# A change to a kernel

A Trainium2 kernel in raw Bass. Each change is traced through the code before it is run; then its result is given, and at the end why.

## The inputs

From the reference program:

~~~python
D_MODEL = 1024
BATCH = 1
SEQ = 256
DEPTH = 2
N_A_LAYERS = DEPTH // 2
N_B_LAYERS = DEPTH - N_A_LAYERS
N_DENSE = (DEPTH + 1) // 2
N_MOE = DEPTH // 2
DN_HEADS = 8
DN_DK = 128
DN_DV = 128
DN_CONV = 4
DN_CHUNK = 64
SW_Q_HEADS = 16
SW_KV_HEADS = 4
SW_HEAD_DIM = 64
SW_WINDOW = 128
SW_BLOCK = 128
D_FF = 2816
N_EXPERTS = 8
TOP_K = 2
D_EXPERT = 2816
DEEP_ALPHA = (2 * DEPTH) ** 0.25
DEEP_BETA = (8 * DEPTH) ** -0.25
LN_EPS = 1e-5
RMS_EPS = 1e-6
kernel_name = "yoco_deltanet_swa_sink_alibi_moe_deepnorm"
_drawn_inputs = setup_inputs
def setup_inputs(seed: int = 0) -> dict:
    key = jax.random.key(seed)
    ks = jax.random.split(key, 20)
    f32 = jnp.float32
    D = D_MODEL
    def nrm(k, shape, scale):
        return jax.random.normal(k, shape, f32) * scale
    dn_in_width = 2 * DN_HEADS * DN_DK + 2 * DN_HEADS * DN_DV + 2 * DN_HEADS
    dt = jnp.exp(jax.random.uniform(ks[3], (N_A_LAYERS, DN_HEADS), f32,
                                    math_log(1e-3), math_log(1e-1)))
    dt_bias = dt + jnp.log(-jnp.expm1(-dt))
    n_kv = SW_KV_HEADS * SW_HEAD_DIM
    w_k = nrm(ks[7], (D, n_kv), D ** -0.5)
    w_v = nrm(ks[8], (D, n_kv), D ** -0.5 * DEEP_BETA)
    return {
        "x": jax.random.normal(ks[0], (BATCH, SEQ, D), f32),
        "dn_w_in": nrm(ks[1], (N_A_LAYERS, D, dn_in_width), D ** -0.5),
        "dn_conv_w": nrm(ks[2], (N_A_LAYERS, DN_CONV, 2 * DN_HEADS * DN_DK + DN_HEADS * DN_DV), DN_CONV ** -0.5),
        "dn_a_log": jnp.log(jax.random.uniform(ks[4], (N_A_LAYERS, DN_HEADS), f32, 1.0, 16.0)),
        "dn_dt_bias": dt_bias,
        "dn_norm_w": 1.0 + nrm(ks[5], (N_A_LAYERS, DN_DV), 0.02),
        "dn_w_out": nrm(ks[6], (N_A_LAYERS, DN_HEADS * DN_DV, D), (DN_HEADS * DN_DV) ** -0.5 * DEEP_BETA),
        "w_kv_shared": jnp.concatenate([w_k, w_v], axis=1),
        "sw_w_q": nrm(ks[9], (N_B_LAYERS, D, SW_Q_HEADS * SW_HEAD_DIM), D ** -0.5),
        "sw_sinks": nrm(ks[10], (N_B_LAYERS, SW_Q_HEADS), 1.0),
        "sw_w_out": nrm(ks[11], (N_B_LAYERS, SW_Q_HEADS * SW_HEAD_DIM, D), (SW_Q_HEADS * SW_HEAD_DIM) ** -0.5 * DEEP_BETA),
        "ffn_w_gu": nrm(ks[12], (N_DENSE, D, 2 * D_FF), D ** -0.5),
        "ffn_w_down": nrm(ks[13], (N_DENSE, D_FF, D), D_FF ** -0.5 * DEEP_BETA),
        "moe_w_router": nrm(ks[14], (N_MOE, D, N_EXPERTS), D ** -0.5),
        "moe_w_gu": nrm(ks[15], (N_MOE, N_EXPERTS, D, 2 * D_EXPERT), D ** -0.5),
        "moe_w_down": nrm(ks[16], (N_MOE, N_EXPERTS, D_EXPERT, D), D_EXPERT ** -0.5 * DEEP_BETA),
        "ln_g": 1.0 + nrm(ks[17], (DEPTH, 2, D), 0.02),
        "ln_b": nrm(ks[18], (DEPTH, 2, D), 0.02),
    }
def setup_inputs(seed=0):
    import zlib
    import numpy as np
    out = dict(_drawn_inputs(seed))
    spreads = {}
    factors = {'dn_norm_w': 8.0, 'sw_sinks': 4.658}
    for name, (base, spread) in spreads.items():
        noise = np.random.default_rng([zlib.crc32(name.encode()), seed]).standard_normal(out[name].shape)
        drawn = base * np.exp(spread * noise) if base else spread * noise
        out[name] = __import__('jax').numpy.asarray(drawn.astype(out[name].dtype))
    for name, factor in factors.items():
        out[name] = (out[name] * factor).astype(out[name].dtype)
    return out
~~~

## The kernel

This version passes the check below. Parts that the changes do not touch are left out, as marked.

~~~python
from contextlib import ExitStack
import concourse.bass as bass
from concourse import mybir
ALU = mybir.AluOpType
ACT = mybir.ActivationFunctionType
AX = mybir.AxisListType
F32 = mybir.dt.float32
F32R = mybir.dt.float32r
U32 = mybir.dt.uint32
I32 = mybir.dt.int32
P = 128
BIG = 1.0e30
# ... lines 13 to 15 left out
AHEAD = 3
def trunk(nc, x_in, w_in, conv_w, a_log, dt_bias, norm_w, w_out, w_kv, w_q, sinks, w_o, w_gu, w_down,
          w_router, moe_gu, moe_down, ln_g, ln_b, out):
    _, T, D = x_in.shape
    NB = T // P
    KD = D // P
# ... lines 22 to 31 left out
    E = w_router.shape[2]
# ... lines 33 to 40 left out
    U_Q = U_KV + 2
    U_O = U_Q + 4
# ... lines 43 to 52 left out
    with ctx:
        def sb(name, shape, dt=F32, where=None):
            return (where or ctx).enter_context(nc.sbuf_tensor(name, shape, dt))
        def sem(name):
            return ctx.enter_context(nc.semaphore(name))
# ... lines 58 to 64 left out
        ones = sb("ones", [P, P])
# ... lines 66 to 70 left out
        lnmu32 = sb("lnmu32", [P, NB])
        lnve = sb("lnve", [P, NB])
        lnrs = sb("lnrs", [P, NB])
        ps = ctx.enter_context(nc.psum_tensor("ps", [P, 8, 512], F32))
# ... lines 75 to 108 left out
        xT_both = sb("xT_both", [P, KD, 2, T], F32R)
        xT_hi, xT_lo = xT_both[:, :, 0, :], xT_both[:, :, 1, :]
        with ExitStack() as a:
            out_hi = sb("out_hi", [P, KD, T], F32R, where=a)
            out_lo = sb("out_lo", [P, KD, T], F32R, where=a)
# ... lines 114 to 120 left out
        with ExitStack() as a:
            kT2 = sb("kT2", [P, HKV, 2, T], where=a)
            vB = sb("vB", [P, NB, HKV * HD], where=a)
            qT = sb("qT", [P, KD, T], where=a)
# ... lines 125 to 127 left out
            oT_hi = sb("oT_hi", [P, KD, T], F32R, where=a)
            oT_lo = sb("oT_lo", [P, KD, T], F32R, where=a)
# ... lines 130 to 136 left out
        xg_hi = sb("xg_hi", [P, KD, P], F32R)
        xg_lo = sb("xg_lo", [P, KD, P], F32R)
# ... lines 139 to 148 left out
        xTf = sb("xTf", [P, KD, T])
# ... lines 150 to 153 left out
        stored = sb("stored", [P, 2, NB, E])
        rowno = sb("rowno", [P, 3, NB * E])
        prow = sb("prow", [P, 6, NB, E])
        psum_row = sb("psum_row", [P, 6, NB, 1])
# ... lines 158 to 160 left out
        wr = sb("wr", [P, KD, E])
        before = sb("before", [P, E, E])
        beaten = sb("beaten", [P, NB * E, 2 * E])
        tied = sb("tied", [P, NB * E, E])
        lgs = sb("lgs", [P, NB, E])
        rank = sb("rank", [P, NB, E])
        pick = sb("pick", [P, 2, NB, E])
        top = sb("top", [P, 2, NB, E])
        m12 = sb("m12", [P, 2, NB, 1])
        sel = sb("sel", [P, NB, E])
        gw = sb("gw", [P, NB, 4])
        place = sb("place", [P, NB, E])
# ... lines 173 to 178 stand in the diff
        x_here, small_here, bcast_here = sem("x_here"), sem("small_here"), sem("bcast_here")
        ln_here, sink_here = sem("ln_here"), sem("sink_here")
        consts = sem("consts")
        turned, turn_hi, turn_lo = sem("turned"), sem("turn_hi"), sem("turn_lo")
        ln_mean, ln_square, ln_var, ln_rstd, ln_done = sem("ln_mean"), sem("ln_square"), sem("ln_var"), sem("ln_rstd"), [sem(f"ln_done{b}") for b in range(NB)]
# ... lines 184 to 197 left out
        o_mm, o_sq, o_ms, o_rms, o_done = (sem(f"o_{n}") for n in ("mm", "sq", "ms", "rms", "done"))
# ... lines 199 to 201 left out
        kB_act, kB_dve, vB_here, qB_here = sem("kB_act"), sem("kB_dve"), sem("vB_here"), sem("qB_here")
        sc_mm, sc_max, sc_exp, sc_prob = sem("sc_mm"), sem("sc_max"), sem("sc_exp"), sem("sc_prob")
# ... lines 204 to 209 stand in the diff
        gathered, xg_turned, xg_hi_here, xg_here = (sem(n) for n in ("gathered", "xg_turned", "xg_hi_here", "xg_here"))
        silu_here, act_here, ff_turned, h_hi, h_here = (sem(n) for n in ("silu_here", "act_here", "ff_turned", "h_hi", "h_here"))
# ... lines 212 to 217 left out
        dve_chain, act_chain, pool_chain = sem("dve_chain"), sem("act_chain"), sem("pool_chain")
# ... lines 219 to 235 left out
        fin = xTf[:, :, :].rearrange("p (b k) t -> p b (k t)", b=NB)
# ... lines 237 to 239 left out
        def xT_part(buf, s):
            return buf[:, 4 * (s % 2):4 * (s % 2) + 4, (s // 2) * P:(s // 2) * P + P]
        @block.sync
        def _(sp_):
# ... lines 244 to 256 left out
            for u in range(QKV // 2):
                load(U_QKV + u, 0, qkv_v[u], "p (k n) -> p k n", k=KD)
# ... lines 259 to 262 left out
            for c in range(FC):
                for t in range(2):
                    load(U_GU + 2 * c + t, 0, gu_v[t * FC + c], "p (k n) -> p k n", k=KD)
            for u in range(FC):
                load(U_DOWN + u, 0, down_v[u], "p (k n) -> p k n", k=2)
            for u in range(2):
                load(U_KV + u, 0, kv_v[u], "p (k n) -> p k n", k=KD)
            for u in range(4):
                load(U_Q + u, 0, q_v[u], "p (k n) -> p k n", k=KD)
            for u in range(4):
                load(U_O + u, 0, o_v[u], "p (k n) -> p k n", k=2)
# ... lines 274 to 296 left out
            def store(i):
                for b in range(NB):
                    sp_.wait_ge(ln_done[b], i + 1)
                    sp_.dma_start(out[0].rearrange("(b p) d -> b p d", p=P)[b], fin[:, b, :]).then_inc(out_done, 16)
            store(3)
            full = sp_.value_load(cint[0:1, 0:1], min_val=0, max_val=T)
# ... lines 303 to 309 left out
        def _(pool):
            n = [0]
            def link(ins):
                n[0] += 1
                ins.then_inc(pool_chain, 1)
            def settle():
                pool.wait_ge(pool_chain, n[0])
# ... lines 317 to 327 left out
            def load_ln(layer, i):
                pool.dma_start(lng[:, :], ln_g[layer, i].partition_broadcast(P)).then_inc(ln_here, 16)
                pool.dma_start(lnb[:, :], ln_b[layer, i].partition_broadcast(P)).then_inc(ln_here, 16)
            link(pool.memset(mhalf[:, :], -0.5))
            link(pool.memset(ones[:, :], 1.0))
# ... lines 333 to 336 left out
            settle()
# ... lines 338 to 349 left out
            settle()
# ... lines 351 to 355 left out
            for gr in range(4):
                s = slice(4 * gr, 4 * gr + 4)
                link(pool.tensor_tensor(Tm[:, s, :], Nm[:, s, :], tri_incl[:, :].unsqueeze(1).to_broadcast([P, 4, P]),
                                        ALU.mult))
            settle()
            for gr in range(4):
                s = slice(4 * gr, 4 * gr + 4)
                pool.tensor_tensor(Nm[:, s, :], Nm[:, s, :],
                                   nbeta[:, gr // 2, 4 * (gr % 2):4 * (gr % 2) + 4].unsqueeze(2).to_broadcast([P, 4, P]),
# ... lines 365 to 368 left out
            for c, s in ((0, egl), (1, eg)):
                pool.tensor_tensor(kt[:, c, :, :], kt[:, c, :, :],
                                   s[:, :].unsqueeze(2).to_broadcast([P, H, P]), ALU.mult).then_inc(kscaled, 1)
# ... lines 372 to 380 left out
            for b in range(NB):
                v = zn[:, b, :].rearrange("p (h d) -> p h d", h=H)
                pool.tensor_tensor(v, v, nw[:, :].unsqueeze(1).to_broadcast([P, H, P]), ALU.mult).then_inc(zn_done, 1)
# ... lines 384 to 386 left out
            def norm(i):
                for b in range(NB):
                    pool.wait_ge(ln_var, 2 * i + b + 1)
                    rsqrt(lnrs[:, b:b + 1], lnve[:, b:b + 1]).then_inc(ln_rstd, 1)
                if i < 3:
                    pool.wait_ge(ln_done[0], i + 1)
                    pool.wait_ge(ln_done[1], i + 1)
                    load_ln((i + 1) // 2, (i + 1) % 2)
            norm(0)
# ... lines 396 to 398 left out
            link(pool.memset(xTf[:, 0:4, :], 0.0))
            settle()
            zeros = xTf[:, 0:4, :].rearrange("p k t -> p (k t)").unsqueeze(1)
            pool.dma_start(xe.rearrange("(r s) d -> s r d", s=P), zeros.to_broadcast([P, 2 * E, D])).then_inc(xe_clear, 16)
            pool.dma_start(ys_v[1].rearrange("e s d -> s e d"), zeros.to_broadcast([P, E, D])).then_inc(ys_clear, 16)
            pool.dma_start(ys[NO_ROW - 2 * P:NO_ROW - P, :], xTf[:, 0:4, :].rearrange("p k t -> p (k t)")).then_inc(ys_clear, 16)
            pool.dma_start(ys[NO_ROW:NO_ROW + P, :], xTf[:, 0:4, :].rearrange("p k t -> p (k t)")).then_inc(ys_clear, 16)
            link(pool.memset(last_place[:, :], float(P)))
# ... lines 407 to 412 stand in the diff
            link(pool.memset(kT2[64:128, :, 0, :], 0.0))
            link(pool.memset(kT2[0:64, :, 1, :], 0.0))
            settle()
            pool.dma_start(sk[:, :], sinks[0].partition_broadcast(P)).then_inc(sink_here, 16)
            for c, (base, op) in enumerate(((0, ALU.is_ge), (P, ALU.is_gt), (0, ALU.is_ge))):
# ... lines 418 to 420 left out
                    select(d, ALU.is_gt, BIG, 0, [[1, P]], -1)
                else:
# ... lines 423 to 428 stand in the diff
            for b in range(NB):
                for i in range(2):
# ... lines 431 to 453 left out
            norm(3)
            full = pool.value_load(cint[0:1, 0:1], min_val=0, max_val=T)
            with pool.If(full > P):
                gathers(1)
                norm(4)
# ... lines 459 to 467 left out
        def _(act):
# ... lines 469 to 477 left out
            def turn(i, groups=range(4)):
                for s in groups:
                    act.wait_ge(turned, 4 * i + s + 1)
                    copy(xT_part(out_hi if i == 1 else xT_hi, s), ps[:, 4 + s, :].rearrange("p (k t) -> p k t", k=4)).then_inc(turn_hi, 1)
            def deviation(i, b, bank):
                act.wait_ge(ln_mean, 2 * i + b + 1)
                act.activation(ps[:, bank + 2 * b:bank + 2 * b + 2, :].rearrange("p b n -> p (b n)"), x[:, b, :], ACT.Square,
                               scale=1.0 / 32, bias=lnmu32[:, b:b + 1], accum_out=lnvr[:, b:b + 1]).then_inc(ln_square, 1)
                act.wait_ge(ln_square, 2 * i + b + 1)
                act.activation(lnve[:, b:b + 1], lnvr[:, b:b + 1], ACT.Copy, bias=1e-5).then_inc(ln_var, 1)
# ... lines 488 to 566 left out
            def identity(gr):
                act.wait_ge(kq_decayed, gr + 1)
                copy(Tm[:, 4 * gr:4 * gr + 4, :], ident[:, :].unsqueeze(1).to_broadcast([P, 4, P])).then_inc(inv_id, 1)
# ... lines 570 to 613 left out
            def take_part(c, t):
# ... lines 615 to 618 left out
                bank = 4 * (c % 2) + 2 * t
                copy(part[:, t, :].rearrange("p (m t) -> p m t", m=2), ps[:, bank:bank + 2, T:2 * T]).then_inc(ffn_part, 1)
# ... lines 621 to 632 left out
            deviation(1, 0, 0)
            cut_hi(U_DOWN + FC - 2 + AHEAD)
            deviation(1, 1, 0)
# ... lines 636 to 680 left out
            cut_hi(U_O + 0 + AHEAD)
# ... lines 682 to 686 left out
            cut_hi(U_O + 1 + AHEAD)
            deviation(2, 0, 4)
            cut_hi(U_O + 2 + AHEAD)
            def xT_copy(i):
                act.wait_ge(turned, 16 + i + 1)
# ... lines 692 to 699 stand in the diff
                def round_xg(s):
                    for i in range(2):
# ... lines 702 to 707 left out
                def turn_of(it, last):
                    for b in range(2):
                        s = E * p + b + 2 * it
                        for l in range(PER_E):
                            j = base + PER_E * b + l
                            if not (last and PER_E * b + l + AHEAD >= PER_IT):
                                cut_hi(j + AHEAD, it)
# ... lines 715 to 721 stand in the diff
                                c, t, a = chunk_unit(l)
                                if c == CHUNKS - 1 and a == 1:
# ... lines 724 to 747 left out
                if p == 0:
                    act.wait_ge(w2_arg, 1)
                    act.activation(gw[:, :, 1:2], gw[:, :, 0:1], ACT.Exp).then_inc(w2_here, 1)
# ... lines 751 to 759 left out
            full = act.value_load(cint[0:1, 0:1], min_val=0, max_val=T)
# ... lines 761 to 766 left out
            for b in range(NB):
                deviation(3, b, 4)
            with act.If(full > P):
                experts(1)
                for b in range(NB):
                    deviation(4, b, 4)
        @block.vector
        def _(dve):
            n = [0]
            def link(ins):
                n[0] += 1
                ins.then_inc(dve_chain, 1)
            def settle():
                dve.wait_ge(dve_chain, n[0])
            def step(ins):
                link(ins)
                settle()
            def cut_lo(j, it=0):
                dve.wait_ge(hi_ready, j + 1 + PER_IT * it)
                dve.tensor_tensor(slot(lo, j), slot(raw, j), slot(hi, j).bitcast(F32), ALU.subtract).then_inc(lo_ready, 1)
            def used(j, it=0):
                dve.wait_ge(unit_used, j + 1 + PER_IT * it)
            def turn(i, groups=range(4)):
                for s in groups:
# ... lines 791 to 797 stand in the diff
                    if bank is not None:
                        if b == 0:
                            dve.wait_ge(block0_done, i + 1)
                        else:
                            used(last)
                        step(dve.scalar_tensor_tensor(out=x[:, b, :], in0=x[:, b, :], scalar=ALPHA, in1=pair(bank, b),
                                                      op0=ALU.mult, op1=ALU.add, accum_out=lnsum[:, b:b + 1]))
                    dve.tensor_scalar(lnmu32[:, b:b + 1], lnsum[:, b:b + 1], -1.0 / (32 * D), None, ALU.mult).then_inc(ln_mean, 1)
                    step(dve.tensor_scalar(lnmu[:, b:b + 1], lnsum[:, b:b + 1], 1.0 / D, None, ALU.mult))
                def centre(b):
                    if b == 0:
                        dve.wait_ge(ln_here, 32 * min(i + 1, 4))
                    link(dve.scalar_tensor_tensor(out=pair(bank or 0, b), in0=x[:, b, :], scalar=lnmu[:, b:b + 1], in1=lng[:, :],
                                                  op0=ALU.subtract, op1=ALU.mult))
                def finish(b):
                    settle()
                    dve.wait_ge(ln_rstd, 2 * i + b + 1)
                    dve.scalar_tensor_tensor(out=x[:, b, :] if i < 3 else fin[:, b, :], in0=pair(bank or 0, b), scalar=lnrs[:, b:b + 1], in1=lnb[:, :],
                                             op0=ALU.mult, op1=ALU.add).then_inc(ln_done[b], 1)
                if bank is None:
                    for b in range(NB):
                        if b and between:
                            between()
                        if summed:
                            summed(b)
                        mean(b)
                    centre(0)
                    centre(1)
                    finish(0)
                else:
                    mean(0)
# ... lines 829 to 834 stand in the diff
                return v.unsqueeze(2).to_broadcast([P, v.shape[1], width])
            dve.sem_inc(conv_step, 12)
# ... lines 837 to 839 left out
            dve.tensor_tensor(wab_lo[:, :, :], wab[:, :, :], wab_hi[:, :, :].bitcast(F32), ALU.subtract).then_inc(ab_cut, 1)
# ... lines 841 to 843 left out
            dve.tensor_tensor(lo[:, 0, half[0]], raw[:, 0, half[0]], hi[:, 0, half[0]].bitcast(F32), ALU.subtract).then_inc(first_lo, 1)
            dve.wait_ge(hi_ready, 1)
            dve.tensor_tensor(lo[:, 0, half[1]], raw[:, 0, half[1]], hi[:, 0, half[1]].bitcast(F32), ALU.subtract).then_inc(lo_ready, 1)
            cut_lo(1)
            cut_lo(2)
            dve.wait_ge(cw_here, 1)
            def project(u):
                for d in range(1, TAPS):
                    for m in range(2):
# ... lines 853 to 858 left out
                        dve.scalar_tensor_tensor(out=conv[:, t, d:T], in0=ps[:, t % 4, 0:T - d], scalar=cw[:, w:w + 1],
                                                 in1=conv[:, t, d:T], op0=ALU.mult, op1=ALU.add).then_inc(conv_step, 1)
                cut_lo(U_QKV + u + AHEAD)
# ... lines 862 to 866 left out
            step(dve.tensor_copy(ab[:, :, :], ps[:, 7, 0:4 * H].rearrange("p (b n) -> p b n", b=NB)))
            dve.wait_ge(bcast_here, 48)
            step(dve.tensor_tensor(sp[1][:, :, :], ab[:, :, H:2 * H], dtb[:, :].unsqueeze(1).to_broadcast([P, NB, H]), ALU.add))
# ... lines 870 to 873 left out
            link(dve.tensor_scalar(sp[0][:, :, :], sp[0][:, :, :], 1.0, None, ALU.add))
            dve.tensor_scalar(sp[4][:, :, :], sp[3][:, :, :], 1.0, None, ALU.add).then_inc(g_dve, 1)
            settle()
            step(dve.reciprocal(beta[:, :, :], sp[0][:, :, :]))
            link(dve.tensor_scalar(nbeta[:, :, :], beta[:, :, :], -1.0, None, ALU.mult))
            dve.wait_ge(g_dve, 2)
            link(dve.scalar_tensor_tensor(out=sp[3][:, :, :], in0=sp[4][:, :, :], scalar=-1.0, in1=sp[3][:, :, :],
                                          op0=ALU.add, op1=ALU.subtract))
            step(dve.reciprocal(sp[2][:, :, :], sp[4][:, :, :]))
            step(dve.tensor_tensor(sp[3][:, :, :], sp[3][:, :, :], sp[2][:, :, :], ALU.mult))
            project(3)
            dve.wait_ge(g_act, 4)
            step(dve.tensor_tensor(sp[5][:, :, :], sp[5][:, :, :], sp[3][:, :, :], ALU.subtract))
            step(dve.scalar_tensor_tensor(out=sp[1][:, :, :], in0=sp[1][:, :, :], scalar=0.0, in1=sp[5][:, :, :],
                                          op0=ALU.max, op1=ALU.add))
            dve.scalar_tensor_tensor(out=g[:, :, :], in0=sp[1][:, :, :], scalar=-1.0,
                                     in1=ea[:, :].unsqueeze(1).to_broadcast([P, NB, H]),
# ... lines 891 to 894 left out
            step(dve.tensor_copy(G[:, :, :], ps[:, 6, 0:2 * H].rearrange("p (b h) -> p b h", b=NB)))
            dve.tensor_tensor(sp[0][:, 0, :], ps[:, 6, 2 * H:3 * H], G[:, 0, :], ALU.subtract).then_inc(g_dve, 1)
            project(6)
            for gr in range(4):
                s = slice(4 * gr, 4 * gr + 4)
                dve.wait_ge(g_pe, 2 + gr)
                dve.tensor_tensor(Nm[:, s, :], ps[:, 4 + gr, :].rearrange("p (h c) -> p h c", h=4),
                                  over(G[:, gr // 2, 4 * (gr % 2):4 * (gr % 2) + 4]), ALU.subtract).then_inc(gdiff, 1)
# ... lines 903 to 916 left out
            dve.tensor_scalar(ss[:, 1, :, :], ss[:, 1, :, :], 1e-6, None, ALU.add).then_inc(ss_here, 1)
# ... lines 918 to 969 left out
            cut_lo(U_Z + 3 + AHEAD)
            def mean_square(gr):
# ... lines 972 to 974 left out
                dve.scalar_tensor_tensor(out=ms[:, s], in0=ms[:, s], scalar=1.0 / DK, in1=ss[:, 0, hs, b],
                                         op0=ALU.mult, op1=ALU.add).then_inc(o_ms, 1)
# ... lines 977 to 996 left out
            for u in range(2):
                cut_lo(U_OUT + u + AHEAD)
            norm(0, 0, U_OUT + 3)
            turn(2)
            for u in range(2, 4):
                cut_lo(U_OUT + u + AHEAD)
            def ffn_rest(c):
                dve.wait_ge(ffn_hi, c + 1)
                s = slice(2 * c, 2 * c + 2)
                dve.tensor_tensor(hT_lo[:, s, :], hf[:, c % 2, :].rearrange("p (m t) -> p m t", m=2),
                                  hT_hi[:, s, :].bitcast(F32), ALU.subtract).then_inc(ffn_lo, 1)
            def add_part(c, t):
# ... lines 1009 to 1013 left out
                bank = 4 * (c % 2) + 2 * t
                dve.tensor_tensor(whole[:, t, :].rearrange("p (m t) -> p m t", m=2), ps[:, bank:bank + 2, 0:T],
                                  part[:, t, :].rearrange("p (m t) -> p m t", m=2), ALU.add).then_inc(ffn_sum, 1)
            for c in range(FC):
                cut_lo(U_GU + 2 * c + AHEAD)
# ... lines 1019 to 1021 left out
                cut_lo(U_GU + 2 * c + 1 + AHEAD)
# ... lines 1023 to 1029 left out
            for u in range(FC - 2):
                cut_lo(U_DOWN + u + AHEAD)
            norm(1, 4, U_DOWN + FC - 1)
            turn(3)
            for u in range(FC - 2, FC):
                cut_lo(U_DOWN + u + AHEAD)
            cut_lo(U_KV + AHEAD)
            used(U_KV)
            for m in range(2):
                dve.tensor_copy(kT2[0:64, 2 * m + 1, 0, :], ps[64:128, m, 0:T]).then_inc(kB_dve, 1)
                dve.tensor_copy(kT2[64:128, 2 * m + 1, 1, :], ps[64:128, m, 0:T]).then_inc(kB_dve, 1)
# ... lines 1041 to 1046 stand in the diff
                st = gi % 2
                dve.wait_ge(sc_mm, gi + 1)
                if gi >= 3:
                    dve.wait_ge(pt_mm, 3 * (gi - 2))
                for i in range(GQ):
                    slope = 2.0 ** (-8.0 * (GQ * gi + i + 1) / HQ)
                    dve.scalar_tensor_tensor(out=sS[:, gi % 3, i, 0:P], in0=dist[:, 0:P], scalar=-slope,
                                             in1=ps[:, 0, i * P:(i + 1) * P], op0=ALU.mult, op1=ALU.add)
                    last = dve.scalar_tensor_tensor(out=sS[:, gi % 3, i, P:3 * P], in0=dist[:, P:3 * P], scalar=-slope,
                                                    in1=ps[:, 1 + i // 2, (i % 2) * T:(i % 2) * T + T],
                                                    op0=ALU.mult, op1=ALU.add)
                last.then_inc(sc_bias, 1)
                dve.wait_ge(sc_bias, gi + 1)
                link(dve.tensor_reduce(smax[:, st, 0, :], sS[:, gi % 3, :, 0:P], AX.X, ALU.max))
                step(dve.tensor_reduce(smax[:, st, 1, :], sS[:, gi % 3, :, P:3 * P], AX.X, ALU.max))
                skb = sk[:, GQ * gi:GQ * gi + GQ].unsqueeze(1).to_broadcast([P, NB, GQ])
                step(dve.tensor_tensor(smax[:, st, :, :], smax[:, st, :, :], skb, ALU.max))
                link(dve.tensor_scalar(nmax[:, st, :, :], smax[:, st, :, :], -1.0, None, ALU.mult))
                dve.tensor_tensor(ske[:, st, :, :], skb, smax[:, st, :, :], ALU.subtract).then_inc(sc_max, 1)
            def probs(gi):
                st = gi % 2
                dve.wait_ge(sc_exp, gi + 1)
                step(dve.tensor_tensor(ssum[:, st, :, :], ssum[:, st, :, :], ske[:, st, :, :], ALU.add))
                step(dve.reciprocal(sinv[:, st, :, :], ssum[:, st, :, :]))
# ... lines 1071 to 1073 left out
            def attended(gi):
                dve.wait_ge(pv_hi, gi + 1)
                s = slice(2 * gi, 2 * gi + 2)
                dve.tensor_tensor(oT_lo[:, s, :], ps[:, 6, :].rearrange("p (k t) -> p k t", k=2),
                                  oT_hi[:, s, :].bitcast(F32), ALU.subtract).then_inc(pv_lo, 1)
            scores(0)
            cut_lo(U_Q + 0 + AHEAD)
# ... lines 1081 to 1085 left out
            cut_lo(U_Q + 1 + AHEAD)
            scores(3)
            attended(1)
            cut_lo(U_Q + 2 + AHEAD)
            probs(2)
            cut_lo(U_Q + 3 + AHEAD)
            cut_lo(U_O + 0 + AHEAD)
            probs(3)
# ... lines 1094 to 1102 stand in the diff
            own = lgs[:, :, :].unsqueeze(3).to_broadcast([P, NB, E, E])
# ... lines 1104 to 1111 stand in the diff
            step(dve.tensor_tensor(by_block(beaten[:, :, E:2 * E]), by_block(tied[:, :, :]),
                                   before[:, :, :].unsqueeze(1).to_broadcast([P, NB, E, E]), ALU.mult))
            step(dve.tensor_reduce(rank[:, :, :], by_block(beaten[:, :, :]), AX.X, ALU.add))
# ... lines 1115 to 1117 left out
            step(dve.tensor_tensor(place[:, :, :], ps[:, 5, 0:NB * E].rearrange("p (b e) -> p b e", b=NB), sel[:, :, :], ALU.mult))
            for b in range(NB):
                last = dve.tensor_scalar(oneh[:, b, :], iota[:, :], place[:, b, 0:1], None, ALU.is_equal)
            last.then_inc(oneh_here, 1)
            cut_lo(U_O + 2 + AHEAD)
# ... lines 1123 to 1162 stand in the diff
                    for i in range(2):
                        dve.wait_ge(xg_hi_here, 2 * s + i + 1)
                        dve.tensor_tensor(xg_lo[:, 4 * i:4 * i + 4, :], ps[:, 6 + i, :].rearrange("p (k s) -> p k s", k=4),
                                          xg_hi[:, 4 * i:4 * i + 4, :].bitcast(F32), ALU.subtract).then_inc(xg_here, 1)
                def rest_h(s, c):
                    dve.wait_ge(h_hi, CHUNKS * s + c + 1)
                    n_ = 4 if c < CHUNKS - 1 else 2
                    dve.tensor_tensor(hE_lo[:, 4 * c:4 * c + n_, :], ps[:, 6 + c % 2, 0:n_ * P].rearrange("p (m s) -> p m s", m=n_),
                                      hE_hi[:, 4 * c:4 * c + n_, :].bitcast(F32), ALU.subtract).then_inc(h_here, 1)
                def turn_of(it, last):
                    for b in range(2):
                        s = E * p + b + 2 * it
                        for l in range(PER_E):
                            j = base + PER_E * b + l
                            if l < GU_E:
# ... lines 1178 to 1183 left out
                                elif c < CHUNKS - 1 and t == 1 and a == 1:
                                    used(j, it)
                                    dve.wait_ge(silu_here, CHUNKS * s + c + 1)
                                    dve.tensor_tensor(actE[:, c % 2, :], sgE[:, c % 2, :], ps[:, 2 * (c % 2) + 1, :],
# ... lines 1188 to 1193 stand in the diff
                                add_picked(1, 0)
                                add_picked(1, 1)
# ... lines 1196 to 1205 left out
                if p:
                    for l in range(AHEAD):
                        cut_lo(base + l)
# ... lines 1209 to 1218 left out
            def add_picked(b, i):
                dve.wait_ge(picked_here[b], 32)
                dve.wait_ge(x_scaled, 1)
                step(dve.scalar_tensor_tensor(out=x[:, b, :], in0=picked[:, b, i, :], scalar=gw[:, b, 2 + i:3 + i],
                                              in1=x[:, b, :], op0=ALU.mult, op1=ALU.add))
            experts(0)
            full = dve.value_load(cint[0:1, 0:1], min_val=0, max_val=T)
            for i in range(2):
                dve.wait_ge(y_hi_here, i + 1)
                last = dve.tensor_tensor(y_lo[:, i, :], ps[:, 4 + i, :], y_hi[:, i, :].bitcast(F32), ALU.subtract)
# ... lines 1229 to 1231 left out
            def add_spread(n_, b, i):
                dve.wait_ge(spread, n_)
                c = slice(512 * i, 512 * i + 512)
                dve.scalar_tensor_tensor(out=x[:, b, c], in0=ps[:, 2 * b + i, :], scalar=g7[:, b, :], in1=x[:, b, c],
                                         op0=ALU.mult, op1=ALU.add, accum_out=lnhalf[:, b, i:i + 1]).then_inc(spread_added, 1)
            def whole_sum(b):
                dve.wait_ge(spread_added, 3 + b)
                step(dve.tensor_tensor(lnsum[:, b:b + 1], lnhalf[:, b, 0:1], lnhalf[:, b, 1:2], ALU.add))
# ... lines 1240 to 1242 left out
            norm(3, None, None, whole_sum, lambda: add_spread(4, 1, 1))
            with dve.If(full > P):
                experts(1)
                for b in range(NB):
                    dve.wait_ge(picked_here[b], 64)
                    for i in range(2):
                        dve.scalar_tensor_tensor(out=x[:, b, :], in0=picked[:, b, i, :], scalar=gw[:, b, 2 + i:3 + i],
                                                 in1=x[:, b, :], op0=ALU.mult, op1=ALU.add,
# ... lines 1251 to 1253 left out
                norm(4, None)
        @block.tensor
        def _(pe):
            def mm(dst, lhsT, rhs, start, stop):
                return pe.matmul(dst, lhsT, rhs, start=start, stop=stop)
            def ready(j, it=0):
                pe.wait_ge(lo_ready, j + 1 + PER_IT * it)
            def turn(i, src, made=None, groups=range(4)):
                for s in groups:
# ... lines 1263 to 1266 left out
                    last.then_inc(turned, 1)
            def busy(n_, bank):
                for _ in range(n_):
                    mm(ps[:, bank, 0:P], ident[:, :], ident[:, :], True, True)
            def turn_x(i, norms):
                def made(s):
                    if s == 2:
                        busy(18, 0)
                    if s % 2 == 0:
                        pe.wait_ge(ln_done[s // 2], norms)
# ... lines 1277 to 1363 left out
            mm(ps[:, 6, 2 * H:3 * H], ones[:, :], g[:, 0, :], True, True).then_inc(g_pe, 1)
# ... lines 1365 to 1445 left out
            def group(bank, products, s):
                for i in range(4):
                    for n_, (lhsT, rhs) in enumerate(products(i)):
                        last = mm(ps[:, bank, i * P:(i + 1) * P], lhsT, rhs, n_ == 0, n_ == len(products(i)) - 1)
# ... lines 1450 to 1493 left out
            def both_parts(j, bank, turned_now):
                ready(j)
                w_hi = slot(hi, j).rearrange("p (k n) -> p k n", k=KD)
                w_lo = slot(lo, j).rearrange("p (k n) -> p k n", k=KD)
                for m in range(2):
                    c = slice(m * P, m * P + P)
                    for k in range(KD):
                        if m == 0 and k % 4 == 0 and turned_now is not None:
                            pe.wait_ge(turn_lo, 4 * turned_now + 3 + k // 4)
                        mm(ps[:, bank + m, :], w_hi[:, k, c], xT_both[:, k, :, :].rearrange("p q t -> p (q t)"), k == 0, False)
                        last = mm(ps[:, bank + m, 0:T], w_lo[:, k, c], xT_hi[:, k, :], False, k == KD - 1)
# ... lines 1505 to 1513 left out
                to_tokens([U_DOWN + u], 2 * u, 2, u == 0, False, halves(4), hT_hi, hT_lo)
            pe.wait_ge(ffn_lo, FC)
# ... lines 1516 to 1521 stand in the diff
                    pe.wait_ge(vB_here, 1)
# ... lines 1523 to 1556 left out
            def project_out(u):
                pe.wait_ge(pv_lo, u + 1)
                to_tokens([U_O + u], 2 * u, 2, u == 0, False, halves(0), oT_hi, oT_lo)
            queries(0)
# ... lines 1561 to 1566 stand in the diff
            queries(2)
            attend(0)
# ... lines 1569 to 1575 left out
            project_out(1)
            attend(2)
# ... lines 1578 to 1589 stand in the diff
                        last = pe.transpose(ps[:, 4 + 2 * b + i, q * P:(q + 1) * P], x[:, b, k * P:(k + 1) * P], ident[:, :])
                    last.then_inc(turned, 1)
# ... lines 1592 to 1609 stand in the diff
            mm(ps[:, 5, E:2 * E], ones[:, :], sel[:, 0, :], False, True).then_inc(pos_mm, 1)
# ... lines 1611 to 1617 stand in the diff
                    k = 4 * i + q
                    for b in range(NB):
                        last = mm(ps[:, 6 + i, q * P:(q + 1) * P], x[:, b, k * P:(k + 1) * P], oneh[:, b, :], b == 0, b == 1)
                last.then_inc(xg_turned, 1)
            def experts(p):
# ... lines 1623 to 1643 left out
                def turn_of(it, final):
                    for b in range(2):
                        s = E * p + b + 2 * it
                        for l in range(PER_E):
                            j = base + PER_E * b + l
                            if l < GU_E:
# ... lines 1650 to 1658 left out
                                for kk in range(4):
                                    k = 4 * a + kk
                                    mm(dst, xg_hi[:, k, :], w_hi[:, kk, :], k == 0, False)
                                    mm(dst, xg_hi[:, k, :], w_lo[:, kk, :], False, False)
                                    last = mm(dst, xg_lo[:, k, :], w_hi[:, kk, :], False, k == KD - 1)
# ... lines 1664 to 1670 stand in the diff
                                    last.then_inc(onehT_mm, 1)
                            else:
# ... lines 1673 to 1704 left out
            full = pe.value_load(cint[0:1, 0:1], min_val=0, max_val=T)
# ... lines 1706 to 1711 left out
            with pe.If(full > P):
                pe.wait_ge(spread_added, 4)
                experts(1)
_INS = ["x", "dn_w_in", "dn_conv_w", "dn_a_log", "dn_dt_bias", "dn_norm_w", "dn_w_out", "w_kv_shared", "sw_w_q",
        "sw_sinks", "sw_w_out", "ffn_w_gu", "ffn_w_down", "moe_w_router", "moe_w_gu", "moe_w_down", "ln_g", "ln_b"]
# ... lines 1717 to 1729 left out
~~~

## The check

Each version is built for the chip and then run in the instruction-level simulator with its race detector on. The run must end, and the outputs must be finite and agree with the reference within bounds. A version can fail by a data race, a semaphore race, a deadlock, NaN or inf, wrong values, a read of memory that it has not written, or a refusal by the build. The simulator fills memory that was never written with NaN and refuses most reads of bytes that still belong to an earlier tile. The race detector takes semaphore waits and drains, with what follows from them, as order. Queue order serves between TensorE's matmuls and transposes, except in the row-tile case below; on another engine it does not order a compute instruction's write after an earlier compute instruction's read, whatever the distance. It also counts as data races, when nothing orders them, two engines on one PSUM bank and 32-partition quadrant, reads included; two matmuls from different row tiles of one tiling mode into one bank and quadrant; and two Pool instructions in which different Q7 cores both read or both write the same 16 partitions, the cores being counted from each operand's start partition. A wait on an engine's compute instruction covers its earlier compute instructions. Most reads of SBUF or PSUM bytes last written under another tensor's name are refused, padding included.

## Change 1, to the kernel above

~~~diff
--- before.py
+++ after.py
@@ -173,6 +173,9 @@
         cmax = sb("cmax", [P, 1])
         cint = sb("cint", [P, 1], I32)
         lnhalf = sb("lnhalf", [P, NB, 2])
+        gbT = sb("gbT", [P, 2, KD])
+        wgb = sb("wgb", [P, 2, KD, E])
+        wsum = sb("wsum", [P, 2, E])
         raw_in = [sem(f"raw_in{i}") for i in range(RAW)]
         hi_ready, lo_ready, unit_used = sem("hi_ready"), sem("lo_ready"), sem("unit_used")
         raw_first, first_hi, first_lo = sem("raw_first"), sem("first_hi"), sem("first_lo")
@@ -204,6 +207,7 @@
         pt_mm, pt_taken, pv_mm, pv_hi, pv_lo = (sem(f"{n}") for n in ("pt_mm", "pt_taken", "pv_mm", "pv_hi", "pv_lo"))
         sc_bias = sem("sc_bias")
         wab_here, wr_here = sem("wab_here"), sem("wr_here")
+        wg_here, wsum_mm, wsum_here = (sem(n) for n in ("wg_here", "wsum_mm", "wsum_here"))
         xT_act, xT_dve, lg_mm, sel_here, w2_here = (sem(n) for n in ("xT_act", "xT_dve", "lg_mm", "sel_here", "w2_here"))
         w2_arg, pos_mm, route_here = (sem(n) for n in ("w2_arg", "pos_mm", "route_here"))
         oneh_here, row_here, xe_clear, dispatched = (sem(n) for n in ("oneh_here", "row_here", "xe_clear", "dispatched"))
@@ -407,6 +411,9 @@
             select(last_place[:, :], ALU.is_ge, 0.0, E - 2, [[-1, E]], 0)
             link(pool.iota(first_row[:, :], [[2 * P, E]], base=-1 - NO_ROW, channel_multiplier=0, allow_small_or_imprecise_dtypes=True))
             pool.dma_start(wr[:, :, :], w_router[0].rearrange("(k p) e -> p k e", p=P)).then_inc(wr_here, 16)
+            with nc.allow_non_contiguous_dma(reason="two vectors of 4 KB turned on the way"):
+                pool.dma_start(gbT[:, 0, :], ln_g[1, 0].rearrange("(k p) -> p k", p=P)).then_inc(wr_here, 16)
+                pool.dma_start(gbT[:, 1, :], ln_b[1, 0].rearrange("(k p) -> p k", p=P)).then_inc(wr_here, 16)
             settle()
             pool.sem_inc(consts, 1)
             norm(1)
@@ -423,6 +430,10 @@
                     select(d, ALU.is_ge, BIG, 0, [[-1, P]], 1)
             settle()
             pool.sem_inc(consts, 1)
+            pool.wait_ge(wr_here, 48)
+            for i in range(2):
+                pool.tensor_tensor(wgb[:, i, :, :], wr[:, :, :], gbT[:, i, :].unsqueeze(2).to_broadcast([P, KD, E]),
+                                   ALU.mult).then_inc(wg_here, 1)
             norm(2)
             pool.wait_ge(xe_clear, 16)
             pool.wait_ge(row_here, 1)
@@ -692,8 +703,9 @@
                 copy(xT_part(xTf, i), ps[:, 4 + i, :].rearrange("p (k t) -> p k t", k=4)).then_inc(xT_act, 1)
             xT_copy(0)
             xT_copy(1)
-            deviation(2, 1, 4)
-            xT_copy(2)
+            act.wait_ge(xT_act, 2)
+            deviation(2, 1, 2)
+            xT_copy(3)
             cut_hi(U_O + 3 + AHEAD)
             def experts(p):
                 base = U_MOE + p * E * PER_E
@@ -715,7 +727,7 @@
                             if p == 0 and last and b == 0 and l == GU_E + 8:
                                 act.wait_ge(dispatched, 32 * NB)
                                 copy(x[:, :, :], x[:, :, :], scale=ALPHA).then_inc(x_scaled, 1)
-                            if p == 0 and it == 0 and b == 0 and l == 6:
+                            if p == 0 and it == 0 and b == 0 and l == 12:
                                 act.wait_ge(onehT_mm, 1)
                                 copy(onehT[:, :, :], ps[:, 5, 0:NB * P].rearrange("p (b t) -> p b t", b=NB)).then_inc(y_out, 1)
                             if l < GU_E:
@@ -791,7 +803,7 @@
                     dve.wait_ge(turn_hi, 4 * i + s + 1)
                     dve.tensor_tensor(xT_part(out_lo if i == 1 else xT_lo, s), ps[:, 4 + s, :].rearrange("p (k t) -> p k t", k=4),
                                       xT_part(out_hi if i == 1 else xT_hi, s).bitcast(F32), ALU.subtract).then_inc(turn_lo, 1)
-            def norm(i, bank, last=None, summed=None, between=None):
+            def norm(i, bank, last=None, summed=None, between=None, risen=None):
                 def pair(bank, b):
                     return ps[:, bank + 2 * b:bank + 2 * b + 2, :].rearrange("p b n -> p (b n)")
                 def mean(b):
@@ -829,6 +841,8 @@
                     centre(0)
                     finish(0)
                     mean(1)
+                    if risen:
+                        risen()
                     centre(1)
                 finish(1)
             def over(v, width=P):
@@ -1041,6 +1055,9 @@
             cut_lo(U_KV + 1 + AHEAD)
             used(U_KV + 1)
             dve.tensor_copy(vB[:, :, :], ps[:, 6:8, 0:HKV * HD]).then_inc(vB_here, 1)
+            dve.wait_ge(wsum_mm, 1)
+            step(dve.tensor_reduce(wsum[:, :, :], ps[:, 2, 0:2 * KD * E].rearrange("p (i k e) -> p i e k", i=2, k=KD), AX.X, ALU.add))
+            dve.tensor_scalar(wsum[:, 0, :], wsum[:, 0, :], 32.0, None, ALU.mult).then_inc(wsum_here, 1)
             dve.wait_ge(sink_here, 16)
             dve.wait_ge(consts, 4)
             def scores(gi):
@@ -1094,9 +1111,11 @@
             attended(2)
             attended(3)
             cut_lo(U_O + 1 + AHEAD)
-            norm(2, 0, U_O + 3)
-            dve.wait_ge(turned, 20)
-            dve.tensor_copy(xT_part(xTf, 3), ps[:, 7, :].rearrange("p (k t) -> p k t", k=4)).then_inc(xT_dve, 1)
+            def turned_sum():
+                dve.wait_ge(turned, 19)
+                dve.tensor_copy(xT_part(xTf, 2), ps[:, 6, :].rearrange("p (k t) -> p k t", k=4)).then_inc(xT_dve, 1)
+                dve.wait_ge(turned, 20)
+            norm(2, 0, U_O + 3, risen=turned_sum)
             each = [P, NB, E]
             square = [P, NB * E, E]
             other = lgs[:, :, :].unsqueeze(2).to_broadcast([P, NB, E, E])
@@ -1104,8 +1123,14 @@
             def by_block(t):
                 return t.rearrange("p (b e) f -> p b e f", b=NB)
             dve.wait_ge(consts, 3)
+            dve.wait_ge(wsum_here, 1)
+            dve.wait_ge(lg_mm, 1)
+            link(dve.tensor_copy(lgs[:, 0, :], ps[:, 0, 0:E]))
             dve.wait_ge(lg_mm, 2)
-            step(dve.tensor_copy(lgs[:, :, :], ps[:, 4, 0:NB * E].rearrange("p (b e) -> p b e", b=NB)))
+            step(dve.scalar_tensor_tensor(out=lgs[:, 1, :], in0=wsum[:, 0, :], scalar=lnmu32[:, 1:2], in1=ps[:, 0, E:2 * E],
+                                          op0=ALU.mult, op1=ALU.add))
+            step(dve.scalar_tensor_tensor(out=lgs[:, 1, :], in0=lgs[:, 1, :], scalar=lnrs[:, 1:2], in1=wsum[:, 1, :],
+                                          op0=ALU.mult, op1=ALU.add))
             link(dve.tensor_tensor(by_block(tied[:, :, :]), other, own, ALU.is_equal))
             link(dve.tensor_tensor(by_block(beaten[:, :, 0:E]), other, own, ALU.is_gt))
             settle()
@@ -1123,40 +1148,47 @@
             def route():
                 for i in range(2):
                     link(dve.tensor_scalar(pick[:, i, :, :], rank[:, :, :], float(i), None, ALU.is_equal))
+                settle()
+                for i in range(2):
+                    link(dve.tensor_tensor(top[:, i, :, :], pick[:, i, :, :], lgs[:, :, :], ALU.mult))
+                settle()
+                for i in range(2):
+                    link(dve.tensor_reduce(m12[:, i, :, :], top[:, i, :, :], AX.X, ALU.add))
+                settle()
+                dve.tensor_tensor(gw[:, :, 0:1], m12[:, 1, :, :], m12[:, 0, :, :], ALU.subtract).then_inc(w2_arg, 1)
+                cut_lo(U_O + 3 + AHEAD)
+            def route_rows():
                 where = rowno[:, 0, :].rearrange("p (b e) -> p b e", b=NB)
                 link(dve.tensor_tensor(where, place[:, :, :], first_row[:, :].unsqueeze(1).to_broadcast(each), ALU.add))
                 link(dve.tensor_tensor(stored[:, 0, :, :], place[:, :, :], last_place[:, :].unsqueeze(1).to_broadcast(each), ALU.is_le))
                 link(dve.tensor_scalar(stored[:, 1, :, :], place[:, :, :], float(P), None, ALU.is_gt))
-                settle()
-                step(dve.tensor_tensor(rowno[:, 1:3, :], stored[:, :, :, :].rearrange("p q b e -> p q (b e)"),
-                                       rowno[:, 0:1, :].to_broadcast([P, 2, NB * E]), ALU.mult))
-                link(dve.tensor_tensor(prow[:, :, :, :].rearrange("p (q i) b e -> p q i (b e)", i=2),
-                                       pick[:, :, :, :].rearrange("p i b e -> p i (b e)").unsqueeze(1).to_broadcast([P, 3, 2, NB * E]),
-                                       rowno[:, :, :].unsqueeze(2).to_broadcast([P, 3, 2, NB * E]), ALU.mult))
-                for i in range(2):
-                    link(dve.tensor_tensor(top[:, i, :, :], pick[:, i, :, :], lgs[:, :, :], ALU.mult))
                 dve.wait_ge(pos_mm, 2)
                 link(dve.tensor_reduce(cmax[:, :], ps[:, 4, 2 * E:3 * E], AX.X, ALU.max))
                 settle()
                 dve.sem_inc(y_out, 1)
-                link(dve.tensor_reduce(psum_row[:, :, :, :], prow[:, :, :, :], AX.X, ALU.add))
-                for i in range(2):
-                    link(dve.tensor_reduce(m12[:, i, :, :], top[:, i, :, :], AX.X, ALU.add))
+                link(dve.tensor_tensor(rowno[:, 1:3, :], stored[:, :, :, :].rearrange("p q b e -> p q (b e)"),
+                                       rowno[:, 0:1, :].to_broadcast([P, 2, NB * E]), ALU.mult))
                 dve.tensor_copy(cint[:, :], cmax[:, :]).then_inc(route_here, 1)
+            def route_sums():
                 settle()
+                step(dve.tensor_tensor(prow[:, :, :, :].rearrange("p (q i) b e -> p q i (b e)", i=2),
+                                       pick[:, :, :, :].rearrange("p i b e -> p i (b e)").unsqueeze(1).to_broadcast([P, 3, 2, NB * E]),
+                                       rowno[:, :, :].unsqueeze(2).to_broadcast([P, 3, 2, NB * E]), ALU.mult))
+                step(dve.tensor_reduce(psum_row[:, :, :, :], prow[:, :, :, :], AX.X, ALU.add))
                 step(dve.tensor_scalar(psum_row[:, :, :, :], psum_row[:, :, :, :], float(NO_ROW), None, ALU.add))
                 dve.tensor_copy(row[:, :, :, :], psum_row[:, :, :, :]).then_inc(row_here, 1)
-                dve.tensor_tensor(gw[:, :, 0:1], m12[:, 1, :, :], m12[:, 0, :, :], ALU.subtract).then_inc(w2_arg, 1)
+            def route_last():
                 for b in range(NB):
                     last = dve.tensor_scalar(oneh7[:, b, :], iota[:, :], place[:, b, E - 1:E], None, ALU.is_equal)
                 last.then_inc(oneh7_here, 1)
-                cut_lo(U_O + 3 + AHEAD)
+            def route_gates():
                 dve.wait_ge(w2_here, 1)
                 step(dve.tensor_scalar(gw[:, :, 2:3], gw[:, :, 1:2], 1.0, None, ALU.add))
                 step(dve.reciprocal(gw[:, :, 2:3], gw[:, :, 2:3]))
                 step(dve.tensor_tensor(gw[:, :, 3:4], gw[:, :, 1:2], gw[:, :, 2:3], ALU.mult))
                 step(dve.tensor_tensor(gpair[:, :, :], pick[:, :, :, E - 1].rearrange("p i b -> p b i"), gw[:, :, 2:4], ALU.mult))
                 link(dve.tensor_reduce(g7[:, :, :], gpair[:, :, :], AX.X, ALU.add))
+            route_parts = {3: route_rows, 5: route_sums, 7: route_last, 9: route_gates}
             def experts(p):
                 base = U_MOE + p * E * PER_E
                 def rest_xg(s):
@@ -1188,6 +1220,8 @@
                                                       ALU.mult).then_inc(act_here, 1)
                             if not (last and PER_E * b + l + AHEAD >= PER_IT):
                                 cut_lo(j + AHEAD, it)
+                            if p == 0 and it == 0 and b == 0 and l in route_parts:
+                                route_parts[l]()
                             if p == 0 and last and b == 1 and l in (GU_E + 4, GU_E + 6):
                                 add_picked(0, (l - GU_E - 4) // 2)
                             if p == 0 and last and b == 1 and l == PER_E - 3:
@@ -1516,6 +1550,8 @@
             to_tokens([U_DOWN + FC - 2, U_DOWN + FC - 1], 2 * (FC - 2), 2, False, True, halves(4), hT_hi, hT_lo, True)
             turn_x(3, 2)
             to_channels(U_KV, [ps[:, m, 0:T] for m in range(2)], 3)
+            pe.wait_ge(wg_here, 2)
+            mm(ps[:, 2, 0:2 * KD * E], ones[:, :], wgb[:, :, :, :].rearrange("p i k e -> p (i k e)"), True, True).then_inc(wsum_mm, 1)
             to_tokens([U_KV + 1], 0, KD, True, True, [[ps[:, 6 + b, 0:HKV * HD]] for b in range(NB)], xT_hi, xT_lo)
             def queries(gi):
                 if gi == 1:
@@ -1561,6 +1597,7 @@
             pe.wait_ge(kB_act, 4)
             pe.wait_ge(kB_dve, 4)
             pe.wait_ge(consts, 4)
+            pe.wait_ge(wsum_here, 1)
             scores(0)
             queries(1)
             scores(1)
@@ -1578,12 +1615,12 @@
             attend(3)
             pe.wait_ge(pv_lo, HKV)
             to_tokens([U_O + 2, U_O + 3], 4, 2, False, True, halves(0), oT_hi, oT_lo, True)
-            def logits(b):
-                for k in range(KD):
-                    last = mm(ps[:, 4, E * b:E * b + E], xTf[:, k, b * P:(b + 1) * P], wr[:, k, :], k == 0, k == KD - 1)
-                last.then_inc(lg_mm, 1)
+            def logits(b, ks, weights):
+                for k in ks:
+                    last = mm(ps[:, 0, E * b:E * b + E], xTf[:, k, b * P:(b + 1) * P], weights[:, k, :], k == 0, k == KD - 1)
+                if KD - 1 in ks:
+                    last.then_inc(lg_mm, 1)
             def turn_block(b):
-                pe.wait_ge(ln_done[b], 3)
                 for i in range(2):
                     for q in range(4):
                         k = 4 * i + q
@@ -1592,18 +1629,21 @@
             def full(n_, bank):
                 for _ in range(n_):
                     mm(ps[:, bank, :], oT_hi[:, 0, 0:P], oT_hi[:, 0:2, :].rearrange("p k t -> p (k t)"), True, True)
+            pe.wait_ge(ln_done[0], 3)
             turn_block(0)
-            pe.wait_ge(wr_here, 16)
-            full(2, 0)
+            pe.wait_ge(wr_here, 48)
+            pe.wait_ge(xT_act, 1)
+            logits(0, range(2), wr)
+            pe.wait_ge(ln_mean, 6)
+            turn_block(1)
+            logits(0, range(2, 4), wr)
             pe.wait_ge(xT_act, 2)
-            logits(0)
-            full(6, 0)
-            turn_block(1)
-            full(3, 3)
+            logits(0, range(4, 8), wr)
+            pe.wait_ge(xT_dve, 1)
+            logits(1, range(4), wgb[:, 0, :, :])
             pe.wait_ge(xT_act, 3)
-            pe.wait_ge(xT_dve, 1)
-            logits(1)
-            full(7, 3)
+            logits(1, range(4, 8), wgb[:, 0, :, :])
+            full(7, 1)
             pe.wait_ge(sel_here, 1)
             mm(ps[:, 5, 0:E], tri_incl[:, :], sel[:, 0, :], True, True)
             mm(ps[:, 5, E:2 * E], tri_incl[:, :], sel[:, 1, :], True, False)
@@ -1611,7 +1651,7 @@
             for b in range(NB):
                 last = mm(ps[:, 4, 2 * E:3 * E], ones[:, :], sel[:, b, :], b == 0, b == 1)
             last.then_inc(pos_mm, 1)
-            full(2, 3)
+            full(2, 1)
             pe.wait_ge(oneh_here, 1)
             for i in range(2):
                 for q in range(4):
@@ -1664,7 +1704,7 @@
                                 last.then_inc(unit_used, 1)
                                 if c >= 1 and t == 0 and a == 1:
                                     turn_h(s, c - 1)
-                                if p == 0 and it == 0 and b == 0 and l == 5:
+                                if p == 0 and it == 0 and b == 0 and l == 11:
                                     pe.wait_ge(oneh7_here, 1)
                                     for bb in range(NB):
                                         last = pe.transpose(ps[:, 5, bb * P:(bb + 1) * P], oneh7[:, bb, :], ident[:, :])
~~~

### Trace

1. The hunks, in order.
- New SBUF tensors `gbT` [128,2,8], `wgb` [128,2,8,8], `wsum` [128,2,8]; semaphores `wg_here`, `wsum_mm`, `wsum_here`.
- Pool: two DMAs into `gbT` on `wr_here` (16 becomes 48); `wgb = wr * gbT`, incrementing `wg_here` twice.
- ACT: `act.wait_ge(xT_act, 2)`, `deviation(2, 1, 2)` (banks 4-5 instead of 6-7), `xT_copy(3)` instead of 2; the `onehT` copy moves to l == 12.
- DVE: `norm` gains `risen`; reduce of bank 2 into `wsum`, times 32; `turned_sum` copies bank 6; `lgs` is formed from bank 0; `route` is split into parts at l = 3, 5, 7, 9.
- PE: ones-matmul into bank 2; `wait_ge(wsum_here, 1)`; logits into bank 0; `turn_block(1)` after `ln_mean` 6; fillers into bank 1; `oneh7` transposes at l == 11.

2. `wr_here`, `gbT`, `wgb`. Three DMAs share the semaphore, and both waiters now ask for 48. The Trainium skill, "DMA: Bandwidth & Descriptors", says only the full count means all data landed; 48 is that count. `gbT[p, i, k] = ln[k*128+p]` matches `wr`'s `(k p)` split. The two Pool multiplies span all 128 partitions from partition 0, so each core keeps its own 16. PE reads `wgb` after `pe.wait_ge(wg_here, 2)`. Is there a cycle? Pool reaches the multiply after `norm(1)`, the memsets and `sem_inc(consts, 1)`; the printed waits there on other engines are `ln_var` and `ln_done` of norm 1, which precede `turn_x(3, 2)`. The select body is left out.

3. The `wsum` matmul. Output is 2*8*8 = 128 fp32 columns of bank 2, `start` and `stop` both set. Bank 2 held `pair(0, 1)` of norm 1 if the left-out lines alias it; `norm(1, 4, ...)` as printed uses banks 4-7, and ACT's `deviation(1, 1, 0)` writes banks 2-3. That write ends before `ln_square`, `ln_var`, `ln_rstd`, `ln_done[1]`, which `turn_x(3, 2)` waits for. DVE reads after `wsum_mm`; `step` orders the reduce before the times 32; PE's `scores(0)` writes banks 1-2 only after `wsum_here`. `queries(0)` comes before that wait, and its banks are left out.

4. The arithmetic. `lnmu32 = -sum/(32*D) = -mu/32`, so `32*Wg*lnmu32 = -mu*Wg`, with Wg the column sum of `g*wr`. Then `(x·(g*wr) - mu*Wg)*rstd + Wb` is the logit of the normed block. This needs `turn_block(1)` to read the pre-norm `x[:, 1, :]`: it is written in `mean(1)`'s `step`, and `ln_mean` reaches 2*2+1+1 = 6 after it. `finish(1)` overwrites it after `dve.wait_ge(turned, 20)`. `turned` counts 16 after four turns, 17-18 for block 0, 19-20 for block 1, agreeing with `16 + i + 1`. `xTf` block 1 now holds un-normed values; its printed readers are `logits(1, ..., wgb[:, 0])` and, later, `fin` as an output. `lnrs[:, 1:2]` is covered by `ln_rstd` 6 in `finish(1)`.

5. Banks 4-7. Does `deviation(2, 1, 2)` meet another engine in 4-5? PE's transposes are covered by `turned` 17, 18; the copies out by `act.wait_ge(xT_act, 2)`. PE next writes bank 5 after `sel_here`, which follows `finish(1)` and `ln_rstd` 6. `turn_block(1)` writes banks 6-7; `deviation(2, 0, 4)` wrote 4-5 only, and `attended(3)`'s read of bank 6 is covered by `pv_lo`. DVE reads 6 after 19 while PE writes 7; ACT reads 7 after 20. The later gather matmuls into 6-7 follow `oneh_here` and `xT_act` 3, which covers both readers.

6. Accumulation in bank 0. `logits(0)` runs k = 0..1, then transposes into 6-7, then 2..7; other banks leave its bits alone. `logits(1)` starts after block 0's group is complete, so its `start` clears bits that nothing needs. `centre(0)` and `finish(0)` used banks 0-1 and are covered by `ln_done[0]` 3. `full(7, 1)` writes bank 1, clear of `centre(1)` in 2-3.

7. Bank 0, DVE against PE. The new read is `dve.wait_ge(lg_mm, 1)` then `dve.tensor_copy(lgs[:, 0, :], ps[:, 0, 0:E])`. `lg_mm` reaches 1 at k = 7 of block 0. PE then issues `logits(1, range(4))` and `logits(1, range(4, 8))`, writing `ps[:, 0, 8:16]` on all 128 partitions. Are those matmuls ordered with the copy?
- PE after the copy? Its waits are `xT_dve` 1 and `xT_act` 3. `xT_dve` comes from `turned_sum`, inside `norm(2, ...)`, before the copy. `xT_act` 3 comes from `xT_copy(3)`, after `deviation(2, 1, 2)` and `turned` 20; neither depends on the copy.
- The copy after PE? DVE's earlier waits are `turned` 20, `ln_rstd` 6, `consts` 3, `wsum_here`, `lg_mm` 1. `turned` 20 precedes `logits(1)` on PE. `ln_rstd` 6 comes from Pool after `ln_var` 6, from ACT's `deviation(2, 1, 2)`, which knows only `turned` 18, `xT_act` 2 and `ln_mean` 6. No path carries `logits(1)`. `lg_mm` 2 is waited for only after the copy.

The columns are disjoint (0:8 against 8:16), but the Trainium skill, "PSUM — Partial Sum Buffer", states that two engines on one bank and quadrant collide whether or not the bytes are the same, and the check counts that as a data race. The old code read both blocks after `lg_mm` 2. The overlap is also likely in time: `xT_copy(3)` is issued after `ln_var` 6, so `logits(1, range(4, 8))` runs about when DVE finishes `finish(1)`. The pair is unordered on every schedule.

8. The routing parts. `route()` is called from lines left out. `w2_arg` still comes early, so ACT's Exp in `experts(0)` does not wait on l = 3..9. `route_rows` reads `place`, settled by its `step`; `rowno[:, 0]` is settled before the multiply; `route_sums` opens with `settle()`. `oneh7_here` at DVE l = 7 precedes PE's wait at l = 11, and ACT's copy at l = 12 follows `onehT_mm`; `cut_hi(15)` is issued before that wait, so PE has its weights to reach l = 11. `route_rows` reads `ps[:, 4, 16:24]` at l = 3; whether PE writes bank 4 by then depends on `dst` and on the `y_out` waits, which are left out. The order of `y_out` increments (DVE, then ACT) is kept through `oneh7_here`.

9. Weighing. Space growth is under 1 KiB per partition. The non-contiguous DMAs carry 1024 elements each under an explicit allowance. The DVE reduce reads one PSUM input with a permuted free pattern inside one bank. The values agree by step 4. The unseen banks of steps 3 and 8 are possible faults only, of the same kind. The bank 0 conflict of step 7 is certain from the printed lines and is met before the expert loop. The forecast is a data race on PSUM bank 0 between DVE's copy after `lg_mm` 1 and PE's `logits(1)` matmuls.

Verdict before the run: it fails with a data race (chance of passing: 6 in 100).

### Result

The version failed with a data race.

~~~text
PsumBankConflict: PSUM bank conflict (core 0): DVE READ(ps) and the earlier PE WRITE(ps) both use PSUM bank 0, partitions 0-31, and nothing orders them: the earlier instruction is PE instruction #2812 and engine DVE is only synchronized with PE instructions through #2804.
Prior Instruction I-10258 :  PE Matmult out=[dt.float32@ps_set+8:[[4096, 128], [1, 8]]] in=[dt.float32@wgb_set+56:[[128, 128], [1, 8]], dt.float32@xTf_set+1920:[[2048, 128], [1, 128]]] start_tensor_calc=False stop_tensor_calc=True tile_size=(128, 128) tile_position=(0, 0)  update:S[lg_mm]++1
Current Instruction I-5610 : DVE TensorCopy wait:S[lg_mm]>=1 out=[dt.float32@lgs_set:[[16, 128], [1, 8]]] in=[dt.float32@ps_set:[[4096, 128], [1, 8]]]  update:S[dve_chain]++1
~~~

## Trying a fix

Step 7 found this: DVE's `lgs[:, 0, :]` copy, released by `lg_mm` 1, reads bank 0 columns 0:8. PE #2812 is `logits(1)` at k = 7, writing columns 8:16; DVE's #2804, eight earlier, fits `logits(0)`'s end. The copy needs `lg_mm` 2.

~~~diff
--- before.py
+++ after.py
@@ -1125,7 +1125,6 @@
             dve.wait_ge(consts, 3)
             dve.wait_ge(wsum_here, 1)
-            dve.wait_ge(lg_mm, 1)
+            dve.wait_ge(lg_mm, 2)
             link(dve.tensor_copy(lgs[:, 0, :], ps[:, 0, 0:E]))
-            dve.wait_ge(lg_mm, 2)
             step(dve.scalar_tensor_tensor(out=lgs[:, 1, :], in0=wsum[:, 0, :], scalar=lnmu32[:, 1:2], in1=ps[:, 0, E:2 * E],
                                           op0=ALU.mult, op1=ALU.add))
~~~

Both DVE reads of bank 0 now follow the last `logits(1)` matmul, and PE's next printed writes, `full(7, 1)`, go to bank 1. No new wait is added: `lg_mm` 2 was already required, and PE reaches it without `lgs`, so no cycle arises. What remains is a fault hidden behind the first, in the left-out bank 4 and `y_out` uses around `route_rows`, or in the altered logits' values; neither looks probable. Chance of passing: 85 in 100.

The patched version passed the check.

The run confirms that with the copy held until `lg_mm` 2 the check passes, and shows no second fault; the patched version was not run on a chip. The patch cures the fault. It gives up the overlap of block 0's read with `logits(1)`, while the split logits matmuls and the pre-norm path stay. Another place to mend, not tried here, is the bank: block 1's logits could go to a bank that neither DVE nor ACT is using then. Bank 1 would serve if the fillers `full(7, 1)` and `full(2, 1)` moved elsewhere.

## Why change 1 failed

The deciding rule stands in the Trainium skill, "PSUM — Partial Sum Buffer": two engines on one bank and quadrant collide even at disjoint columns. Before the change one copy read both blocks after `lg_mm` 2, which covered every logits matmul.

A chip would be harmed whenever the accesses overlap in time: that page reports status 1004 and mostly wrong reads (not run).

The trace in hindsight. Step 7 decided it, and its finding holds. Its list "which knows only `turned` 18, `xT_act` 2 and `ln_mean` 6" is incomplete: it leaves out ACT's waits on its own `ln_square`, and the body of `cut_hi` is not printed. Its list of DVE's earlier waits is incomplete too: it leaves out, among others, `used(last)` and `ln_here` inside `norm(2, ...)`. None of these gives DVE a path that carries `logits(1)`: the message puts DVE's knowledge of PE at #2804, before the eight matmuls of `logits(1)`. Steps 2, 3 and 8 left doubts on unprinted lines (select body, `queries(0)` banks, `dst`, `y_out` waits). The patched version differs in none of them, so its pass in the simulator clears those doubts and bears out step 4's arithmetic within the check's bounds.

To carry over. When a PSUM read moves to an earlier semaphore count, list the matmuls that follow that increment and check that each one that writes the same bank and quadrant is ordered with the read, before it or after it; disjoint columns do not protect the read.
